# A change to a kernel

A Trainium2 kernel in Tile. Each change is traced through the code before it is run; then its result is given, and at the end why.

## The inputs

From the reference program:

~~~python
D_MODEL = 1024
BATCH = 1
SEQ = 256
DEPTH = 1
D_CONV = D_MODEL // 2
D_POOL = D_MODEL // 2
D_SC = D_MODEL // 2
CONV_A_K = 31
SC_K = 3
POOL_WINDOWS = (2, 4, 8, 16)
N_POOL_GROUPS = len(POOL_WINDOWS)
POOL_GROUP_DIM = D_POOL // N_POOL_GROUPS
POOL_OUT_DIM = D_MODEL // N_POOL_GROUPS
MAX_WINDOW = max(POOL_WINDOWS)
N_BRANCH = 3
PROJ_SPLITS = (D_CONV, 2 * D_CONV, 2 * D_CONV + D_POOL, 2 * D_CONV + D_POOL + D_SC,
               2 * D_CONV + D_POOL + 2 * D_SC, 2 * D_CONV + D_POOL + 3 * D_SC)
D_IN_PROJ = 2 * D_CONV + D_POOL + 3 * D_SC + N_BRANCH * D_MODEL
N_MEM = 256
XATTN_HEADS = 4
XATTN_HEAD_DIM = D_MODEL // XATTN_HEADS
MOE_GROUPS = 4
EXPERTS_PER_GROUP = 4
N_EXPERTS = MOE_GROUPS * EXPERTS_PER_GROUP
EXPERT_TOP_K = 2
D_EXPERT = D_MODEL // 4
EPS = 1e-6
GRID_W = 64
ATT_HEADS = 8
ATT_KV_HEADS = 2
ATT_HEAD_DIM = 64
ATT_Q_DIM = ATT_HEADS * ATT_HEAD_DIM
ATT_KV_DIM = ATT_KV_HEADS * ATT_HEAD_DIM
ATT_BLOCK = 128
ROPE_THETA = 10000.0
X_HEADS = 4
def setup_inputs(seed=0):
    out = dict(first_inputs(seed))
    for name, value in second_inputs(seed + 1).items():
        if name != "x":
            out[name + "_2"] = value
    return out
def setup_inputs(seed=0):
    import zlib
    import numpy as np
    out = dict(_drawn_inputs(seed))
    spreads = {}
    factors = {'pool_scale': 3.448,
     'norm_x_g': 8.0,
     'norm_mem_g': 3.503,
     'b_rg': 28.109,
     'b_re': 22.265,
     'q_norm_g_2': 8.0,
     'k_norm_g_2': 6.54,
     'conv_b_2': 3.912,
     'hg_lb_2': 2.778,
     'hg_out_norm_g_2': 3.006}
    for name, (base, spread) in spreads.items():
        noise = np.random.default_rng([zlib.crc32(name.encode()), seed]).standard_normal(out[name].shape)
        drawn = base * np.exp(spread * noise) if base else spread * noise
        out[name] = jnp.asarray(drawn.astype(out[name].dtype))
    for name, factor in factors.items():
        out[name] = (out[name] * factor).astype(out[name].dtype)
    return out
~~~

## The kernel

This version passes the check below. Parts that the changes do not touch are left out, as marked.

~~~python
import copy
from contextlib import ExitStack, contextmanager
import numpy as np
import concourse.bacc as bacc
import concourse.bass as bass
import concourse.tile as tile
from concourse import mybir
from concourse.bass_utils import run_bass_kernel_spmd
F32 = mybir.dt.float32
F32R = mybir.dt.float32r
U8 = mybir.dt.uint8
AF = mybir.ActivationFunctionType
# ... lines 13 to 15 left out
P = 128
T = 256
D = 1024
EPS = 1e-6
PE = ("pe", None)
# ... lines 21 to 32 left out
    def both(name, groups, turn, rows=np.arange(1024)):
# ... lines 34 to 94 left out
VOFF = {}
# ... lines 96 to 102 left out
        self.hi, self.lo, self.nk = hi, lo, nk
# ... lines 104 to 120 left out
        self.pe, self.on, self.done, self.busy = False, None, False, False
# ... lines 122 to 129 left out
class Clock:
    LAG = 0.13
    def __init__(self):
        self.free = {"pe": 0.0, "dve": 0.0, "act": 0.0, "dma": 1.7}
        self.log, self.last, self.func = {}, 0.0, None
    @staticmethod
    def span(ap):
        row = ap.ap[0][0]
        lo = ap.offset % row
        return ap.tensor.name, lo, lo + sum(s * (n - 1) for s, n in ap.ap[1:]) + 1
    def when(self, reads, writes=(), eng=None):
        t = 0.0
        for aps, every in ((reads, False), (writes, True)):
            for ap in aps:
                name, lo, hi = self.span(ap)
# ... lines 145 to 148 left out
    def issue(self, eng, cost, reads, writes, lag=0.0):
        end = max(self.free[eng], self.when(reads, writes, eng)) + cost
        self.free[eng] = end
        end += lag
        for ap in writes:
            name, lo, hi = self.span(ap)
# ... lines 155 to 157 left out
        for ap in reads:
            name, lo, hi = self.span(ap)
# ... lines 160 to 196 left out
class Net:
    BANKS, MORE = 4, 6
    HI, LO, STG = 4, 3, 6
# ... lines 200 to 206 left out
        self.V = Engine(self.c, tc.nc.vector, "dve")
        self.S = Engine(self.c, tc.nc.scalar, "act")
# ... lines 209 to 213 left out
        self.big = pool("big", 8)
# ... lines 215 to 221 left out
        self.live, self.held = [], {}
        self.pieces, off = [], 0
        for name, _, rows, cols in PLAN:
# ... lines 225 to 231 left out
    def name(self, s):
        self.uid += 1
        return f"{s}{self.uid}"
    def tile(self, pool, shape, dt, tag, bufs):
        t = pool.tile(shape, dt, tag=tag, name=self.name(tag), bufs=bufs)
        name, ring = t.tensor.name, self.rings.setdefault((id(pool), tag), [])
        if len(ring) >= bufs:
            busy = self.busy() if tag == "b" else {x.tensor.name for x in self.kept.get(tag, {}).values()}
            old = min([x for x in ring if x not in busy] or ring, key=self.c.used)
            self.c.born(name, self.c.used(old))
            ring.remove(old)
        ring.append(name)
        return t
# ... lines 245 to 259 left out
    def t8(self, dt=F32):
        return self.tile(self.big, [P, 8, T], dt, "t8", 8)
# ... lines 262 to 267 left out
    def row(self, tag, bufs=1, pool=None):
        return self.tile(pool or self.sml, [P, T], F32, tag, bufs)
    def vec(self, name, i, n=1):
        o, _ = VOFF[name]
# ... lines 272 to 278 left out
    def spawn(self, gen, prio):
        t = Task(gen, prio, self.now)
        self.tasks.append(t)
        self.tasks.sort(key=lambda x: x.prio)
        return t
# ... lines 284 to 295 left out
        at = t.at()
# ... lines 297 to 301 left out
    def wait(*ts):
        yield None, lambda: max(t.ready for t in ts) if all(t.done for t in ts) else None
# ... lines 304 to 323 left out
    def room(self, tag, bufs):
# ... lines 325 to 327 left out
    def split_weight(self, eng, n, src):
# ... lines 329 to 334 left out
        else:
            lo = self.tile(self.wsp, [P, 1024], F32R, "wlo", self.LO)[:, :w]
# ... lines 337 to 346 left out
    def cost(self, n):
        name, nk, nc, _ = self.pieces[n]
        return nk * nc / 1024 * (1.3 if name.startswith("w_e") else 2.7)
    def load(self, most=1 << 30):
        while self.n_dma < min(len(self.pieces), most):
            _, nk, nc, off = self.pieces[self.n_dma]
# ... lines 353 to 366 left out
        for _ in range(n):
# ... lines 368 to 375 left out
        at = c.when([], [out])
# ... lines 377 to 392 left out
    def need(self, t, until=None):
# ... lines 394 to 413 left out
    def drain(self, *ts):
        for t in ts:
            self.need(t)
    def bank(self, n=1):
        def free():
            if len(self.live) + n > self.banks:
                return None
            ring, busy = self.rings.get((id(self.ps), "b"), []), self.busy()
            idle = sorted(self.c.used(x) for x in ring if x not in busy)
            k = n - 1 - (8 - len(ring))
            return 0.0 if k < 0 else idle[k] if k < len(idle) else None
        yield "pe", free
        bs = [self.bank_tile() for _ in range(n)]
        return bs[0] if n == 1 else bs
    def acquire(self, tag, n, most):
        yield None, lambda: 0.0 if self.held.get(tag, 0) + n <= most else None
        self.held[tag] = self.held.get(tag, 0) + n
# ... lines 431 to 441 left out
    def unbank(self, *bs):
        for b in bs:
            self.live.remove(b.tensor.name)
    def gtile(self):
        self.banks = self.BANKS
        room = lambda: len(self.busy()) <= 6
# ... lines 448 to 454 left out
        for _ in range(n):
# ... lines 456 to 466 left out
    def take(self, name):
        nm, nk, ncol, _ = self.pieces[self.used]
# ... lines 469 to 472 left out
        hi, lo = self.whi.pop(self.used), self.wlo.pop(self.used)
# ... lines 474 to 479 left out
        at = self.c.when(aps, out)
        while at > self.now + 0.1 and self.advance():
            pass
    def mm(self, out, lhsT, rhs, start, stop):
        n = size(rhs)
        slow = rhs.dtype == F32
        self.c.issue("pe", max(0.107 if slow else 0.027, 0.0022 + n * (4 if slow else 1) / 2400.0), [lhsT, rhs], [out])
        self.nc.tensor.matmul(out, lhsT, rhs, start=start, stop=stop, skip_group_check=True)
    def transpose(self, out, in_, ident):
        self.c.issue("pe", 0.213, [in_], [out])
        self.nc.tensor.transpose(out, in_, ident)
# ... lines 491 to 493 left out
        for _ in range(npc):
# ... lines 495 to 524 left out
        for _ in range(npc):
# ... lines 526 to 544 left out
        return Act(*[self.tile(p, [P, 2, T], F32R, "ea", 6) for _ in range(2)], nk)
# ... lines 546 to 553 left out
    def split_gain(self, act, x, gain, k):
        self.S.activation(act.hi[:, k], x[:, k], AF.Copy, scale=gain)
        self.V.scalar_tensor_tensor(act.lo[:, k], x[:, k], gain, act.hi[:, k], op0=ALU.mult, op1=ALU.subtract)
# ... lines 557 to 563 left out
        self.S.activation(s, ms, AF.Abs_reciprocal_sqrt, bias=self.eps if eps is None else eps)
        return s
    def newton(self, out, ms, w, seed, eps=EPS):
        a = self.small(w)
        self.V.scalar_tensor_tensor(a, ms, eps, seed, op0=ALU.add, op1=ALU.mult)
        self.V.scalar_tensor_tensor(a, a, -0.5, seed, op0=ALU.mult, op1=ALU.mult)
        self.V.scalar_tensor_tensor(out, a, 1.5, seed, op0=ALU.add, op1=ALU.mult)
# ... lines 571 to 598 left out
    def rms(self, tiles, r, rc=None):
        b = yield from self.bank()
        for n, acc in enumerate(tiles):
# ... lines 602 to 613 left out
        self.unbank(b)
    def memory(self, mem, gname, act, r=None, rc=None):
        m, st = self.t8(), self.Sum(self, "macc")
        self.dma(self.nc.sync, m, mem)
        def parts():
# ... lines 619 to 624 left out
            if r is not None:
                for k in range(0, 8, 2):
                    st.add(m[:, k:k + 2])
                    yield
        t = self.spawn(parts(), 2)
        act.dep = [t] * 8
        return (self.rms_task(st, t, None, rc, 2), self.rms_task(st, t, r, None, 6)) if r is not None else t
    def k_proj(self, name, act, g, kT, rt, r):
        ps = self.lin(name, act)
        def ev():
            yield from self.wait(rt)
# ... lines 636 to 639 left out
    def v_proj(self, name, act, g, v, rt, rc):
        ps = self.lin_tok(name, act)
        def ev():
            yield from self.wait(rt)
# ... lines 644 to 647 left out
    def softmax(self, ps, scale, nscale):
        nb, sm, rs = [self.col(2, "smx", 16) for _ in range(3)]
        self.V.tensor_reduce(nb, ps, axis=AX.X, op=ALU.max)
        self.V.tensor_mul(nb, nb, nscale)
        p = self.t2("prob", 4, self.ph[0])
# ... lines 653 to 658 left out
        for i in range(2):
            self.V.tensor_scalar(p[:, i], p[:, i], rs[:, i:i + 1], None, op0=ALU.mult)
        return p
    def scales(self, rt, rc, by):
        sc = [self.col(2, "scl", 4) for _ in range(2)]
        def gen():
            yield from self.wait(rt)
            for t, b in zip(sc, (by, -by)):
                self.V.tensor_scalar(t, rc, b, None, op0=ALU.mult)
        return self.spawn(gen(), 0), sc
    def transpose_p(self, p):
        b = yield from self.bank()
        bt = b.rearrange("p (a t) -> p a t", a=2)
        for m in range(2):
            for i in range(2):
                self.transpose(bt[:, m, i * P:(i + 1) * P], p[:, i, m * P:(m + 1) * P], self.ident)
        pT = self.t2("probT", 2, self.ph[0])
        yield
        self.S.copy(pT, bt)
        self.unbank(b)
        return pT
    def xhead(self, h, q, kT, v, out, deps, vdep, sc):
        yield from self.wait(*deps)
        yield from self.acquire("prob", 1, 4)
        b = yield from self.bank()
# ... lines 684 to 688 left out
        p = yield from self.softmax(s, *sc)
        self.unbank(b)
# ... lines 691 to 694 left out
        b = yield from self.bank()
# ... lines 696 to 703 left out
        self.unbank(b)
    def xattn(self, name, act, rt, rc, kT, v, kdep, vdep, fill):
        out = self.new_act()
        self.warm(AF.Exp)
        sct, sc = self.scales(rt, rc, 1.0 / 16)
        def ev(q, ps):
            for s in self.PAIRS:
                self.S.copy(q[:, s], ps[:, s])
                yield
        for g in range(2):
# ... lines 714 to 716 left out
            for h in (2 * g, 2 * g + 1):
                t = self.spawn(self.xhead(h, q, kT, v, out, (qd, kdep[g], sct), vdep, sc), 1)
# ... lines 719 to 721 left out
    def consts(self):
# ... lines 723 to 743 left out
        self.ident = c[:, 0:128]
# ... lines 745 to 751 left out
    def warm_up(self):
        b = self.bank_tile()
        for _ in range(self.WARM):
            self.mm(b[:, :P], self.ones1024, self.ones1024, True, True)
        self.unbank(b)
# ... lines 757 to 760 left out
    def late_consts(self):
# ... lines 762 to 765 left out
        m32 = self.t8().rearrange("p a t -> p (a t)")[:, :7 * P].rearrange("p (l t) -> p l t", l=7)
        self.dma(nc.sync, m32, a["masks"])
        nc.gpsimd.tensor_copy(self.masks, m32)
    def router_gain(self):
        yield None, lambda: self.c.when([self.wr32])
        for k in range(8):
            self.V.tensor_scalar(self.wr[:, k], self.wr32[:, k], self.vec("norm_ffn_g", k), None, op0=ALU.mult)
# ... lines 773 to 777 left out
    def mixer(self, raw, rt, r, act, keys, values):
        V, S = self.V, self.S
# ... lines 780 to 782 left out
        def a_ev(g, ps):
            yield from self.wait(rt)
# ... lines 785 to 797 left out
        conv = self.spawn(self.conv_a(apad, a_done, aact), 5)
# ... lines 799 to 802 left out
        def c_ev(g, ps):
            s = self.t2("ev", 2)
            S.copy(s, ps[:, 0:2])
# ... lines 806 to 812 left out
        def conv_c():
            for b in range(4):
                yield from self.wait(*c_done[:b // 2 + 1])
# ... lines 816 to 818 left out
                for j in (1, 2):
                    V.scalar_tensor_tensor(cc[:, b], cpad[:, b, j:j + T], wj(j), cc[:, b],
                                           op0=ALU.mult, op1=ALU.add)
                yield
        cconv = self.spawn(conv_c(), 1)
        cact = self.new_act(4)
        ps = self.lin(w, act)
        def cb_ev(ps):
            yield from self.wait(cconv)
            for g, s in enumerate(self.PAIRS):
# ... lines 829 to 832 left out
        def gates(n=2):
# ... lines 834 to 838 left out
            for _ in range(n):
# ... lines 840 to 844 left out
        merged = [self.v4() for _ in range(2)]
        mdep = [None, None]
        def c_out(g, ps):
            yield from self.wait(g2[g][1])
# ... lines 849 to 854 left out
        bands = self.t8().rearrange("p a t -> p (a t)")[:, :1536].rearrange("p (b t) -> p b t", b=4)
        self.dma(self.nc.sync, bands, self.a["bands"])
        ps = self.lin_tok(w, act)
        u = self.ph[0].tile([P, 2, 512], F32, name="u")
        def u_ev(ps):
            for i in range(2):
                S.copy(u[:, i], ps[i])
# ... lines 862 to 864 left out
        def pool_task():
            yield from self.wait(ud)
            for g in range(2):
                b = yield from self.bank()
# ... lines 869 to 875 left out
                self.unbank(b)
                yield
        pt = self.spawn(pool_task(), 1)
        g1 = gates()
        self.need(pt)
        def p_out(g, ps, dep):
            yield from self.wait(g1[g][1], dep)
            for s in self.PAIRS:
                t = self.t2()
                for i in range(2):
                    m = s.start + i
                    V.scalar_tensor_tensor(t[:, i], ps[:, m], self.vec("pool_scale", 4 * g + m),
                                           g1[g][0][:, m], op0=ALU.mult, op1=ALU.mult)
# ... lines 889 to 891 left out
        for g in range(2):
            ps = self.gtile()
            (whi, wlo), = self.take("w_pool_grp")
            for m in range(4):
                ms, k = slice(m * P, (m + 1) * P), 2 * g + m // 2
                self.mm(ps[:, m], whi[:, ms], pact.hi[:, k], m % 2 == 0, False)
                self.mm(ps[:, m], whi[:, ms], pact.lo[:, k], False, False)
# ... lines 899 to 905 left out
        def a_out(g, ps):
            yield from self.wait(g0[g][1], mdep[g])
            ts = [self.t2("ev", 2) for _ in self.PAIRS]
# ... lines 909 to 911 left out
            for j, (t, s) in enumerate(zip(ts, self.PAIRS)):
# ... lines 913 to 915 left out
            for j, t in enumerate(ts):
# ... lines 917 to 920 left out
        self.drain(*[t for t in mact.dep[4:5]])
        return mact
    def conv_a(self, apad, done, aact):
        V, S = self.V, self.S
        acc = self.v4()
        for g in range(2):
            yield from self.wait(done[g])
# ... lines 928 to 932 left out
            for j in range(1, 31):
                for b in bs:
                    V.scalar_tensor_tensor(acc[:, b], apad[:, b, j:j + T], w(b, j), acc[:, b],
                                           op0=ALU.mult, op1=ALU.add)
# ... lines 937 to 939 left out
        b = yield from self.bank()
# ... lines 941 to 946 left out
        st = self.Sum(self, "macc")
        for s in self.PAIRS:
            st.add(acc[:, s])
        yield PE
        self.mean_bc(var, st.acc, self.ones512)
# ... lines 952 to 954 left out
        self.unbank(b)
        yield
        for i in range(4):
            V.scalar_tensor_tensor(acc[:, i], acc[:, i], self.vec("ln_a_g", i), rl, op0=ALU.mult, op1=ALU.mult)
            S.activation(acc[:, i], acc[:, i], AF.Silu, bias=self.vec("ln_a_b", i))
            yield
        for g, s in enumerate(self.PAIRS):
            self.split(aact, 2 * g, 2, acc[:, s])
            yield
    def residual(self, name, act, gname, turn=0):
        nxt = self.new_act() if gname else None
        st = self.Sum(self)
        ts = []
        def ev(g, ps):
# ... lines 969 to 976 left out
            for j in range(2):
                k = 4 * g + 2 * j
                st.add(self.x[:, k:k + 2])
                yield
        both = self.lin_both(name, act, turn) if turn else None
        for g in range(2):
            ps = next(both) if turn else self.lin(name, act)
            ts.append(self.evac(ev(g, ps), nxt, range(4 * g, 4 * g + 4)))
        return nxt, st, ts
    def rms_task(self, st, after, r, rc=None, prio=0):
        def gen():
            if after is not None:
                yield from self.wait(after)
                self.warm(AF.Abs_reciprocal_sqrt)
            yield from self.rms(st.tiles, r, rc)
        return self.spawn(gen(), prio)
    def pc(self, w):
        return self.col(2 * w, "rt", 24).rearrange("p (i e) -> p i e", i=2)
    def first_max(self, src):
        V = self.V
        b4 = lambda t: t.to_broadcast([P, 2, 4])
        mx, oh, im = self.pc(1), self.pc(4), self.pc(1)
        V.tensor_reduce(mx, src, axis=AX.X, op=ALU.max)
        V.tensor_tensor(oh, src, b4(mx), op=ALU.is_ge)
        V.tensor_mul(oh, oh, self.idx4[:, None, :].to_broadcast([P, 2, 4]))
        V.tensor_reduce(im, oh, axis=AX.X, op=ALU.max)
        V.tensor_tensor(oh, oh, b4(im), op=ALU.is_equal)
        return mx, oh
    def route(self, rc, sel):
        V, S = self.V, self.S
        bank = yield from self.bank()
        lg = bank[:, 0:40].rearrange("p (i e) -> p i e", i=2)
# ... lines 1009 to 1014 stand in the diff
        for i in range(2):
            V.scalar_tensor_tensor(l[:, i], lg[:, i], rc[:, i:i + 1], self.br, op0=ALU.mult, op1=ALU.add)
        mg, ohg = self.first_max(l[:, :, 0:4])
        yield PE
        rkp = bank[:, 64:72].rearrange("p (i g) -> p i g", i=2)
        cnt = bank[:, 72:76]
        self.mm(rkp[:, 0], self.tri, ohg[:, 0], False, True)
        self.mm(rkp[:, 1], self.ones, ohg[:, 0], False, False)
        self.mm(rkp[:, 1], self.tri, ohg[:, 1], False, True)
        for i in range(2):
            self.mm(cnt, self.ones, ohg[:, i], False, i == 1)
        eg, sg = self.pc(4), self.pc(1)
        V.tensor_sub(eg, l[:, :, 0:4], b4(mg))
        S.activation(eg, eg, AF.Exp)
        le = l[:, :, 4:20].rearrange("p i (g e) -> p i g e", g=4)
        pr = self.t1(32).rearrange("p (i g e) -> p i g e", i=2, g=4)
        for i in range(2):
            V.tensor_mul(pr[:, i], le[:, i], ohg[:, i, :, None].to_broadcast([P, 4, 4]))
        ls = self.pc(4)
        for i in range(2):
# ... lines 1035 to 1041 left out
        V.tensor_reduce(rk, rm, axis=AX.X, op=ALU.add)
        for g in range(4):
            for i in range(2):
                V.tensor_scalar(sel[:, i, g], self.iota, rk[:, i], ohg[:, i, g:g + 1],
                                op0=ALU.is_equal, op1=ALU.mult)
        self.routed = (ohg, rk)
        yield
        cm = self.pc(1)
        V.tensor_reduce(cm[:, 0], cnt, axis=AX.X, op=ALU.max)
        V.tensor_copy(self.most, cm[:, 0])
        self.unbank(bank)
        V.tensor_reduce(sg, eg, axis=AX.X, op=ALU.add)
        l2 = self.pc(4)
        V.scalar_tensor_tensor(l2, oh1, -3.0e38, ls, op0=ALU.mult, op1=ALU.add)
        _, oh2 = self.first_max(l2)
        V.tensor_add(oh1, oh1, oh2)
        V.tensor_mul(ex, ex, oh1)
        V.tensor_reduce(s2, ex, axis=AX.X, op=ALU.add)
        V.tensor_mul(s2, s2, sg)
        V.reciprocal(s2, s2)
        sv = self.col(16).rearrange("p (i e) -> p i e", i=2)
# ... lines 1063 to 1074 stand in the diff
        self.V.scalar_tensor_tensor(s, h[:, T:2 * T], sc[:, 1 + e:2 + e], s, op0=ALU.mult, op1=ALU.mult)
        yield PE
        for j in range(2):
            self.transpose(h[:, j * P:(j + 1) * P], s[:, j * P:(j + 1) * P], self.ident)
        yield
# ... lines 1080 to 1087 stand in the diff
            self.mm(h, xh[:, k], wlo, False, False)
            self.mm(h, xl[:, k], whi, False, k == nk - 1)
            k += 1
        return k
    def down_mm(self, y, ea, k, whi, wlo, first, last):
        for half in range(2):
            o, cs = y[half], slice(half * 512, (half + 1) * 512)
# ... lines 1095 to 1101 stand in the diff
        past = p.tile([P, 2, 1], F32, name="past")
# ... lines 1103 to 1112 stand in the diff
            V.tensor_sub(lo, s, hi)
            return hi, lo
        for g in range(4):
            sel = p.tile([P, 2, P], F32R, tag="osel", name=self.name("osel"))
            selT = p.tile([P, T], F32R, tag="oselT", name=self.name("oselT"))
            for i in range(2):
                V.tensor_scalar(sel[:, i], self.iota, past[:, i], ohg[:, i, g:g + 1], op0=ALU.is_equal, op1=ALU.mult)
            b = bank()
# ... lines 1121 to 1129 stand in the diff
                self.gather_split(xg[:, 0, k], xg[:, 1, k], b, k)
            y = gt().flat
            for e in range(4):
                h, k = bank(), 0
                ups, downs = loads[4 * g + e]
                for n in ups:
# ... lines 1136 to 1148 stand in the diff
                V.tensor_sub(yt[:, 1, cs], y[half], yt[:, 0, cs])
            for half in range(2):
                o = gt()
                for m in range(4):
                    for c in range(2):
                        d = (4 * half + m) * P
                        self.mm(o[:, m], yt[:, c, d:d + P], selT, c == 0 and m % 2 == 0, c == 1)
                for s in self.PAIRS:
                    k = slice(4 * half + s.start, 4 * half + s.stop)
                    V.tensor_add(self.x[:, k], self.x[:, k], o[:, s])
    def gather(self, out, xh, xl, sel, k):
        for n, (xp, i) in enumerate([(xp, i) for i in range(2) for xp in (xh, xl)]):
            self.mm(out, xp[:, i, k * P:(k + 1) * P], sel[:, i], n == 0, n == 3)
    def gather_split(self, hi, lo, ps, k):
        g = self.vec("norm_ffn_g", k)
        self.S.activation(hi, ps, AF.Copy, scale=g)
        self.V.scalar_tensor_tensor(lo, ps, g, hi, op0=ALU.mult, op1=ALU.subtract)
    def moe(self, st, xdone, fill):
        V, S = self.V, self.S
        p = self.ph[0]
        rc = self.col(2, "rc", 2)
        rt = self.rms_task(st, xdone[1], None, rc)
        xh, xl = [self.t8(F32R).rearrange("p a t -> p (a t)").rearrange("p (i d) -> p i d", i=2) for _ in range(2)]
        sel = p.tile([P, 2, 4, P], F32R, name="sel")
        sc = p.tile([P, 4, 8], F32, name="sc")
        self.most = p.tile([P, 1], mybir.dt.int32, name="most")
        def xtok():
            for half in range(2):
                yield from self.wait(xdone[half])
                for i in range(2):
                    b = yield from self.bank()
                    for j in range(4):
                        self.transpose(b[:, j * P:(j + 1) * P], self.x[:, half * 4 + j, i * P:(i + 1) * P], self.ident)
                    yield
                    cs = slice(half * 512, half * 512 + 512)
                    S.copy(xh[:, i, cs], b)
                    V.tensor_sub(xl[:, i, cs], b, xh[:, i, cs])
                    self.unbank(b)
                    yield
        def routing():
# ... lines 1189 to 1197 stand in the diff
        loads = [(of("w_e_gu", e), of("w_e_down", e)) for e in range(16)]
# ... lines 1199 to 1243 stand in the diff
            gs = slice(g * P, (g + 1) * P)
            (h,), k = self.gbanks(1), 0
            for _ in range(4):
                for wb in self.take("w_e_gu"):
                    self.settle(wb + (xgh[:, k, gs], xgl[:, k, gs]), [h])
                    k = self.up_mm(h, xgh[:, :, gs], xgl[:, :, gs], [wb], k)
                    self.run()
            ea = self.new_ea()
            t = self.groups[-1][1] = self.spawn(self.expert_hidden(h, sc[:, g], e % 4, ea), 0)
            return ea, t
        def combine(g, y, after):
            yt = self.t8(F32R).rearrange("p a t -> p (a t)").rearrange("p (c d) -> p c d", c=2)
            for j in range(2):
                cs = slice(j * 512, j * 512 + 512)
                S.copy(yt[:, 0, cs], y[j])
                V.tensor_sub(yt[:, 1, cs], y[j], yt[:, 0, cs])
                yield
            for m in range(8):
                if m % 4 == 0:
                    yield "pe", lambda: 0.0 if after is None else after.ready if after.done else None
                for c in range(2):
                    self.mm(dn[m // 2][:, m % 2], yt[:, c, m * P:(m + 1) * P], selT[:, g],
# ... lines 1266 to 1268 left out
        for e in range(16):
            (ea, t), nxt = nxt, hidden(e + 1) if e < 15 else None
# ... lines 1271 to 1277 left out
            for k in range(2):
                (whi, wlo), = self.take("w_e_down")
                self.settle((whi, wlo, ea[0][:, k], ea[1][:, k]), y)
                self.down_mm(y, ea, k, whi, wlo, e % 4 == 0 and k == 0, e % 4 == 3 and k == 1)
                self.run()
            if e % 4 == 3:
                last = own[1] = self.spawn(combine(e // 4, y, last), 0)
# ... lines 1285 to 1287 left out
    def block1(self):
        x = self.x
        self.dma(self.nc.sync, self.vecs, self.a["vecs"])
        for i, (k, n) in enumerate(((0, 2), (2, 2), (4, 4))):
# ... lines 1292 to 1294 left out
        raw, act, st, r = self.new_act(), self.new_act(), self.Sum(self), self.row("r", 2)
        def parts():
            for k in range(0, 8, 2):
# ... lines 1298 to 1300 left out
                st.add(x[:, k:k + 2])
                yield
        def start():
            yield from self.wait(rt)
            late = None
            for k in range(0, 8, 2):
                h = self.t2()
                for i in range(2):
                    self.V.scalar_tensor_tensor(h[:, i], x[:, k + i], self.vec("norm_mix_g", k + i), r,
                                                op0=ALU.mult, op1=ALU.mult)
# ... lines 1311 to 1316 left out
        pt = self.spawn(parts(), 1)
        raw.dep = [pt] * 8
        rt = self.rms_task(st, pt, r, None, 1)
        act.dep = [self.spawn(start(), 1)] * 8
        rm, rmc = self.row("rm"), self.col(2, "rmc", 1)
        vd, kd, mt, tl = [], [], [], []
        def keys(load):
# ... lines 1324 to 1328 left out
            self.spawn(self.router_gain(), 9)
            tl.extend((self.t8(), self.t8().rearrange("p a t -> p (a t)").rearrange("p (i d) -> p i d", i=2)))
# ... lines 1331 to 1336 left out
        act, st, xd = self.residual("w_o", mact, "norm_x_g", 4)
        rc = self.col(2, "rc", 2)
        rt = self.rms_task(st, xd[1], None, rc)
        self.show("x1", x)
        with self.phase("xattn", t4=2):
            o = self.xattn("w_xq", act, rt, rc, tl[1], tl[2], kd, vd, values)
            self.drain(*o.dep)
# ... lines 1344 to 1346 left out
        _, st, xd = self.residual("w_xo", o, None)
        self.show("x2", x)
        self.kT2 = self.t8()
        def fill2():
            self.kd2 = [self.k_proj("w_xkv_2", mem2, g, self.kT2, self.mt2[1], self.rm2) for g in range(2)]
        with self.phase("moe"):
            dn = self.moe(st, xd, fill2)
        return dn
    def between(self, dn):
        V, x = self.V, self.x
# ... lines 1357 to 1359 left out
        st, sg = self.Sum(self), self.Sum(self, "macc")
        r, rc, rf = self.row("r", 2), self.col(2, "rc", 2), self.row("rl")
        def first():
# ... lines 1363 to 1369 left out
            for j in range(4):
                k = 2 * j
                st.add(x[:, k:k + 2])
# ... lines 1373 to 1375 left out
            b, c = bs = yield from self.bank(2)
            self.mean_bc(b[:, :T], st.acc, self.ones1024)
            self.mean_bc(c[:, :T], sg.acc, self.ones1024)
            yield
            def mix(o, w):
                m = self.small(w)
                V.tensor_scalar(m, b[:, o:o + w], EPS, None, op0=ALU.mult)
# ... lines 1383 to 1385 left out
            self.mean_col(b[:, T:T + 2], st.acc)
# ... lines 1387 to 1391 left out
        def second():
            yield from self.wait(t)
# ... lines 1394 to 1397 left out
            self.unbank(*bs)
        def scale():
            yield from self.wait(t2)
            for k in range(8):
                V.scalar_tensor_tensor(x[:, k], x[:, k], self.vec("norm_f_g", k), rf, op0=ALU.mult, op1=ALU.mult)
                yield
        t = self.spawn(first(), 0)
        t2 = self.spawn(second(), 1)
        act.dep = [t] * 8
        self.xt = self.spawn(scale(), 8)
        return act, t, t2, r, rc
    def mixer2(self, act, rt, rct, r, rc):
        V, S = self.V, self.S
# ... lines 1411 to 1416 left out
        def bounds():
# ... lines 1418 to 1424 left out
            V.tensor_scalar(lbm, lb, -1.0, 1.0, op0=ALU.mult, op1=ALU.add)
            yield
        bt = self.spawn(bounds(), 3)
        p = self.ph[0]
        w = "w_in_2"
        f, kk, qq = [self.t8().rearrange("p (d a) t -> p d a t", d=2) for _ in range(3)]
# ... lines 1431 to 1434 left out
        def f_ev(d, ps):
            yield from self.wait(rt, bt)
# ... lines 1437 to 1440 left out
            for b in range(4):
                V.tensor_scalar(f[:, d, b], f[:, d, b], lbm[:, d, b:b + 1], lb[:, d, b:b + 1],
                                op0=ALU.mult, op1=ALU.add)
# ... lines 1444 to 1452 left out
        def a_ev(ps):
            for s in self.PAIRS:
                S.copy(qa[:, s], ps[:, s])
# ... lines 1456 to 1460 left out
        def k_ev(ps):
            yield from self.wait(rt)
# ... lines 1463 to 1467 left out
        heads = self.spawn(self.gqa(qa, ka, vt, deps, sqs, rct, rc), 2)
        deps["f"] = [self.evac(f_ev(d, self.lin(w, act))) for d in range(2)]
        deps["q"] = self.evac(mul_r(q, self.lin(w, act), AF.Silu))
        deps["hg"] = hg = self.spawn(self.hgrn(f, kk, qq, q, vt, sg, deps), 1)
        def v_ev(g, ps):
            yield from self.wait(rct)
# ... lines 1474 to 1478 left out
        def g_ev(ps):
            yield from self.wait(deps["k"])
# ... lines 1481 to 1498 left out
    def gqa(self, qa, ka, vt, deps, sqs, rt, rc):
        V, S = self.V, self.S
        rq, rk = self.v4(), self.row("rk", 1, self.ph[0])[:, None]
        self.pairs, self.mact = [], None
        def pair(b):
            yield from self.acquire("prob", 2, 4)
            bs = yield from self.bank(2)
            sc = [x.rearrange("p (a t) -> p a t", a=2) for x in bs]
            probs = []
            for j in range(2):
                rows = slice(64 * j, 64 * j + 64)
                for i in range(2):
                    self.mm(sc[j][:, i], rq[rows, b, i * P:(i + 1) * P], rk[rows, 0], i == 0, True)
            yield
            for j in range(2):
                p = yield from self.softmax(sc[j], *[t[:, :, b, j] for t in qs])
                probs.append(p)
                self.unbank(bs[j])
                yield
            yield None, lambda: 0.0 if len(deps["v"]) == 2 else None
            yield from self.wait(*deps["v"])
# ... lines 1520 to 1526 left out
            ob = yield from self.bank()
# ... lines 1528 to 1534 left out
            S.copy(qa[:, b], o)
            self.unbank(ob)
            yield None, lambda: None if self.mact is None else 0.0
            mact = self.mact
            S.copy(mact.hi[:, b], qa[:, b])
            V.tensor_sub(mact.lo[:, b], qa[:, b], mact.hi[:, b])
            mact.mark(b)
        yield from self.wait(deps["a"], rt)
        b = yield from self.bank()
# ... lines 1544 to 1548 left out
        qs = [self.col(16).rearrange("p (i b j) -> p i b j", i=2, b=4) for _ in range(2)]
        fl = [t.rearrange("p i b j -> p i (b j)") for t in qs]
        rb = rc[:, :, None].to_broadcast([P, 2, 8])
# ... lines 1552 to 1554 left out
        self.unbank(b)
# ... lines 1556 to 1558 left out
        V.tensor_scalar(fl[0], r3, 1.0 / 8, None, op0=ALU.mult)
        V.tensor_scalar(fl[1], r3, -1.0 / 8, None, op0=ALU.mult)
        yield
        swap = [i ^ 1 for i in range(32)]
        for n in range(0, 4, 2):
# ... lines 1564 to 1566 left out
            V.scalar_tensor_tensor(y, x, self.vec("q_norm_g_2", 0), self.bc(self.cos, 2), op0=ALU.mult, op1=ALU.mult)
            V.scalar_tensor_tensor(sw, sw, self.vec("q_norm_sw", 0), self.bc(self.sin, 2), op0=ALU.mult, op1=ALU.mult)
            V.tensor_add(y, y, sw)
            yield
        yield from self.wait(deps["k"])
        sq = self.t2("sq", 2)[:, 0]
        S.activation(sq, ka, AF.Square)
        b = yield from self.bank()
# ... lines 1575 to 1578 left out
        self.unbank(b)
        V.scalar_tensor_tensor(ka, ka, self.vec("k_norm_g_2", 0), rr, op0=ALU.mult, op1=ALU.mult)
# ... lines 1581 to 1585 left out
        self.pairs = [self.spawn(pair(b), 2) for b in range(4)]
    def hgrn(self, f, kk, qq, q, vt, sg, deps):
        V, S = self.V, self.S
        flat = lambda t: t.rearrange("p a t -> p (a t)")
        yield from self.wait(*deps["f"], deps["q"])
# ... lines 1591 to 1593 left out
        at = self.t8().rearrange("p (i n) t -> p i n t", i=2)
# ... lines 1595 to 1606 left out
        def prod(lhs, rhs):
            b = yield from self.bank()
# ... lines 1609 to 1613 left out
        for i in range(2):
            b, bt = yield from prod(lambda n: ds(xs, n, i), lambda n: ds(flat(q), n, i))
            yield
            S.copy(at[:, i, :, i * P:(i + 1) * P], bt)
            self.unbank(b)
        gv = f.rearrange("p d a t -> p d (a t)")
        ga = self.ph[0].tile([P, 2, 512], F32, name="ga")
        def mix(h):
            xs = self.t4()
            S.copy(halves(xs, h)[0], halves(kf, h)[0])
            S.copy(halves(xs, h)[1], halves(kb, h)[1])
# ... lines 1625 to 1627 left out
        for n_, h in enumerate(LEVELS):
# ... lines 1629 to 1631 left out
            bch = lambda ap: ap[:, :, None].to_broadcast([P, nb, h])
# ... lines 1633 to 1647 left out
            for i in range(2):
                dst, (b, bt) = at[:, i, :, i * P:(i + 1) * P], banks[i]
                if h < 32:
                    V.copy_predicated(dst, self.masks[:, n_, None, :].to_broadcast([P, 4, P]), bt)
                else:
                    for j in range(P // h):
                        c = (j ^ 1) * h
                        S.copy(dst[j * h:(j + 1) * h, :, c:c + h], bt[j * h:(j + 1) * h, :, c:c + h])
                self.unbank(b)
            yield
        for si in range(2):
# ... lines 1659 to 1661 left out
            S.copy(at[:, si, :, (1 - si) * P:(2 - si) * P], bt)
            self.unbank(b)
        yield None, lambda: None if self.mact is None else 0.0
        mact = self.mact
        def tail(n):
            bb = yield from self.bank()
# ... lines 1668 to 1677 left out
            self.unbank(bb)
            mb = yield from self.bank()
# ... lines 1680 to 1682 left out
            self.unbank(mb)
            V.scalar_tensor_tensor(o, o, self.vec("hg_out_norm_g_2", 0), rr, op0=ALU.mult, op1=ALU.mult)
            self.split(mact, 4 + n, 2, o)
        yield from self.wait(*deps["v"], self.sgd)
        self.tails = [self.spawn(tail(n), 1) for n in (0, 2)]
    def squared(self, st, y, banks, gname):
        V, S = self.V, self.S
# ... lines 1690 to 1692 left out
        for k, b in banks:
            st.add(b, keep="acc" if k == 6 else "sq" if k == 4 and len(banks) == 2 else None)
            yield
            for i in range(2):
                if end:
                    V.tensor_scalar(y[:, k + i], b[:, i], self.vec(gname, k + i), None, op0=ALU.mult)
# ... lines 1699 to 1701 left out
    def lin_post(self, name, act, gname, gnext, fill=None, col=False, together=False):
        y, st = self.t8(), self.Sum(self, "macc")
# ... lines 1704 to 1708 left out
    def post(self, y, st, after, gnext, fill=None, col=False):
        V, x = self.V, self.x
# ... lines 1711 to 1715 left out
        def fin():
            yield from self.wait(rt, after)
# ... lines 1718 to 1763 left out
    def ffn(self, act, rt, r):
        V, S = self.V, self.S
        def hidden(i, ps, ea):
            yield from self.wait(rt)
# ... lines 1768 to 1786 left out
        def group(i):
            ps = self.lin("w_up_2", act)
            ea = self.new_act(2)
# ... lines 1790 to 1793 left out
        for i in range(0, 22, 2):
            if i < 18:
                ahead.append(group(i + 4))
            ea = ahead.pop(0)
# ... lines 1798 to 1801 left out
        y, st = self.t8(), self.Sum(self, "macc")
# ... lines 1803 to 1806 left out
    def block2(self, dn, out):
# ... lines 1808 to 1822 left out
        with self.phase("xattn2", t4=2):
            o = self.xattn("w_xq_2", act, rt, rc, self.kT2, v, self.kd2, vd, fill)
            self.drain(*o.dep)
        act, rt, r = self.lin_post("w_xo_2", o, "post_x_g_2", "pre_ffn_g_2")
        self.show("x6", self.x)
        with self.phase("ffn", t4=2, pad=2, padw=258):
            y, st, t = self.ffn(act, rt, r)
# ... lines 1830 to 1910 left out
~~~

## The check

Each version is built for the chip and then run in the instruction-level simulator with its race detector on. The run must end, and the outputs must be finite and agree with the reference within bounds. A version can fail by a data race, a semaphore race, a deadlock, NaN or inf, wrong values, a read of memory that it has not written, or a refusal by the build. The simulator fills memory that was never written with NaN and refuses most reads of bytes that still belong to an earlier tile. Tile gives a tile its slot at its first write; tiles of one tag take their slots in the order in which the code first writes them, while other ready work may be reordered; a deadlock over slots is found when the kernel is built.

## Change 1, to the kernel above

~~~diff
--- before.py
+++ after.py
@@ -1009,6 +1009,8 @@
         for k in range(8):
             for i in range(2):
                 self.mm(lg[:, i], self.x[:, k, i * P:(i + 1) * P], self.wr[:, k], i == 0 and k == 0, k == 7)
+            if k % 2 and k < 7:
+                yield PE
         l = self.t1(40).rearrange("p (i e) -> p i e", i=2)
         b4 = lambda t: t.to_broadcast([P, 2, 4])
         yield
@@ -1063,12 +1065,14 @@
         V.tensor_copy(sv[:, :, 0:1], rc[:, :, None])
         V.tensor_mul(sv[:, :, 1:5], ex, b4(s2))
         self.sv = sv
-    def slot_scalars(self, out, bank, sel, g):
-        o = bank[:, g * 8:g * 8 + 5]
-        for i in range(2):
-            self.mm(o, sel[:, i].bitcast(F32), self.sv[:, i, 0:5], i == 0 and g == 0, i == 1)
-        self.V.tensor_copy(out, o)
-        self.V.tensor_scalar(out[:, 1:5], out[:, 1:5], out[:, 0:1], None, op0=ALU.mult)
+    def slot_scalars(self, out, bank, sels):
+        n = len(sels)
+        b = bank[:, :8 * n].rearrange("p (g e) -> p g e", g=n)[:, :, 0:5]
+        for g, sel in enumerate(sels):
+            for i in range(2):
+                self.mm(b[:, g], sel[:, i].bitcast(F32), self.sv[:, i, 0:5], i == 0 and g == 0, i == 1)
+        self.V.tensor_copy(out[:, :, 0:5], b)
+        self.V.tensor_mul(out[:, :, 1:5], out[:, :, 1:5], out[:, :, 0:1].to_broadcast([P, n, 4]))
     def expert_hidden(self, h, sc, e, ea):
         s = self.tile(self.ph[0], [P, T], F32, "hs", 2)
         self.S.activation(s, h[:, 0:T], AF.Silu, scale=sc[:, 0:1])
@@ -1080,8 +1084,8 @@
         hv = h[:, :T].rearrange("p (j t) -> p j t", j=2)
         self.S.copy(ea[0], hv)
         self.V.tensor_sub(ea[1], hv, ea[0])
-    def new_ea(self):
-        return [self.tile(self.ph[0], [P, 2, P], F32R, "mea", 4) for _ in range(2)]
+    def new_ea(self, bufs=4):
+        return [self.tile(self.ph[0], [P, 2, P], F32R, "mea", bufs) for _ in range(2)]
     def up_mm(self, h, xh, xl, wb, k, nk=8):
         for whi, wlo in wb:
             self.mm(h, xh[:, k], whi, k == 0, False)
@@ -1095,7 +1099,7 @@
             self.mm(o, ea[0][:, k], whi[:, cs], first, False)
             self.mm(o, ea[0][:, k], wlo[:, cs], False, False)
             self.mm(o, ea[1][:, k], whi[:, cs], False, last)
-    def overflow(self, xh, xl, loads):
+    def overflow(self, xh, xl, loads, room):
         V, S = self.V, self.S
         p = self.ph[0]
         ohg, rk = self.routed
@@ -1103,10 +1107,13 @@
         V.tensor_scalar(past, rk, float(-P), None, op0=ALU.add)
         bank = lambda: self.ps.tile([P, 512], F32, tag="b", name=self.name("b_"))
         gt = lambda: Group([bank() for _ in range(2)])
+        st, hl, xg, yt = [t.rearrange("p a t -> p (a t)") for t in room]
+        xg = xg.rearrange("p (c k t) -> p c k t", c=2, k=8)
+        yt = yt.rearrange("p (c d) -> p c d", c=2)
+        turn = [0]
         def load(n):
-            s = p.tile([P, 1024], F32, tag="ost", name=self.name("ost"))
-            hi = p.tile([P, 1024], F32R, tag="ohi", name=self.name("ohi"))
-            lo = p.tile([P, 1024], F32R, tag="olo", name=self.name("olo"))
+            turn[0] ^= 1024
+            s, hi, lo = st[:, turn[0]:turn[0] + 1024], hl[:, :1024], hl[:, 1024:]
             off = self.pieces[n][3]
             self.nc.sync.dma_start(s, self.a["wstream"][off:off + P * 1024].rearrange("(p w) -> p w", p=P))
             S.copy(hi, s)
@@ -1121,9 +1128,9 @@
             for i in range(2):
                 self.transpose(b[:, i * P:(i + 1) * P], sel[:, i].bitcast(F32), self.ident)
             S.copy(selT, b[:, :T])
-            sc = p.tile([P, 8], F32, tag="osc", name=self.name("osc"))[:, 0:5]
-            self.slot_scalars(sc, bank(), sel, 0)
-            xg = p.tile([P, 2, 8, P], F32R, tag="oxg", name=self.name("oxg"))
+            sc = p.tile([P, 1, 8], F32, tag="osc", name=self.name("osc"))
+            self.slot_scalars(sc, bank(), [sel])
+            sc = sc[:, 0, 0:5]
             for k in range(8):
                 b = bank()[:, :P]
                 self.gather(b, xh, xl, sel, k)
@@ -1136,13 +1143,12 @@
                     hi, lo = load(n)
                     k = self.up_mm(h, xg[:, 0], xg[:, 1], [(hi[:, c * 512:(c + 1) * 512], lo[:, c * 512:(c + 1) * 512])
                                                            for c in range(2)], k)
-                ea = self.new_ea()
+                ea = self.new_ea(2)
                 for _ in self.expert_hidden(h, sc, e, ea):
                     pass
                 for k in range(2):
                     hi, lo = load(downs[k])
                     self.down_mm(y, ea, k, hi, lo, e == 0 and k == 0, e == 3 and k == 1)
-            yt = p.tile([P, 2, 1024], F32R, tag="oy", name=self.name("oy"))
             for half in range(2):
                 cs = slice(half * 512, half * 512 + 512)
                 S.copy(yt[:, 0, cs], y[half])
@@ -1189,9 +1195,36 @@
             yield from self.wait(rt)
             yield from self.route(rc, sel)
         xt, ro = self.spawn(xtok(), 1), self.spawn(routing(), 0)
+        selT = p.tile([P, 4, T], F32R, name="selT")
+        xgh, xgl = [p.tile([P, 8, 4 * P], F32R, name=n) for n in ("xgh", "xgl")]
+        def scalars():
+            yield from self.wait(ro)
+            b = yield from self.bank()
+            self.slot_scalars(sc, b, [sel[:, :, g] for g in range(4)])
+            self.unbank(b)
+        def selt():
+            yield from self.wait(ro)
+            for j in range(2):
+                b = yield from self.bank()
+                for g in range(2):
+                    for i in range(2):
+                        self.transpose(b[:, g * T + i * P:g * T + (i + 1) * P], sel[:, i, 2 * j + g].bitcast(F32),
+                                       self.ident)
+                yield
+                S.copy(selT[:, 2 * j:2 * j + 2], b.rearrange("p (g t) -> p g t", g=2))
+                self.unbank(b)
+        def gathers(k):
+            yield from self.wait(ro, xt)
+            b = yield from self.bank()
+            self.gather(b, xh, xl, sel.rearrange("p i g s -> p i (g s)"), k)
+            yield
+            self.gather_split(xgh[:, k], xgl[:, k], b, k)
+            self.unbank(b)
+        gd = [self.spawn(gathers(k), 1) for k in range(8)]
+        sct, sT = self.spawn(scalars(), 2), self.spawn(selt(), 3)
         self.warm(AF.Exp)
         fill()
-        self.drain(ro, xt)
+        self.drain(ro, xt, *gd, sct, sT)
         while self.tasks:
             self.need(self.tasks[0])
         of = lambda nm, e: [i for i, x in enumerate(PLAN) if x[:2] == (nm, e)]
@@ -1199,45 +1232,18 @@
         ET = mybir.EngineType
         most = self.nc.values_load(self.most[0:1, 0:1], engines=[ET.PE, ET.Activation, ET.DVE, ET.SP],
                                    min_val=0, max_val=T)
+        room = [self.t8()] + [self.t8(F32R) for _ in range(3)]
         clock = copy.deepcopy(self.c.__dict__)
         with self.phase("ovf"):
             with self.tc.If(most > P):
-                self.overflow(xh, xl, loads)
+                self.overflow(xh, xl, loads, room)
         self.c.__dict__.update(clock)
         self.lend(self.LEND)
         with self.phase("moe1"):
-            return self.experts(xh, xl, sel, sc)
-    def experts(self, xh, xl, sel, sc):
+            return self.experts(xgh, xgl, sc, selT)
+    def experts(self, xgh, xgl, sc, selT):
         V, S = self.V, self.S
-        p = self.ph[0]
-        selT = p.tile([P, 4, T], F32R, name="selT")
-        xgh, xgl = [p.tile([P, 8, 4 * P], F32R, name=n) for n in ("xgh", "xgl")]
-        def scalars():
-            b = yield from self.bank()
-            for g in range(4):
-                self.slot_scalars(sc[:, g, 0:5], b, sel[:, :, g], g)
-            self.unbank(b)
-        def selt():
-            for j in range(2):
-                b = yield from self.bank()
-                for g in range(2):
-                    for i in range(2):
-                        self.transpose(b[:, g * T + i * P:g * T + (i + 1) * P], sel[:, i, 2 * j + g].bitcast(F32),
-                                       self.ident)
-                yield
-                S.copy(selT[:, 2 * j:2 * j + 2], b.rearrange("p (g t) -> p g t", g=2))
-                self.unbank(b)
-        def gathers(k):
-            b = yield from self.bank()
-            self.gather(b, xh, xl, sel.rearrange("p i g s -> p i (g s)"), k)
-            yield
-            self.gather_split(xgh[:, k], xgl[:, k], b, k)
-            self.unbank(b)
-        gd = [self.spawn(gathers(k), 1) for k in range(8)]
-        sct = self.spawn(scalars(), 2)
-        sT = self.spawn(selt(), 3)
         self.warm(AF.Silu)
-        self.drain(*gd, sct, sT)
         dn = [self.bank_now().rearrange("p (a t) -> p a t", a=2) for _ in range(4)]
         def hidden(e):
             g = e // 4
~~~

### Trace

1. Hunks.
- `route`: `yield PE` after k = 1, 3, 5 of the `lg` accumulation.
- `slot_scalars`: all groups in one call; a strided PSUM view `b`, one copy, one broadcast `tensor_mul`.
- `new_ea(bufs=4)`: tag "mea" gets a parameter.
- `overflow`: takes `room`, four "t8" tiles, in place of tags ost, ohi, olo, oxg, oy.
- `overflow`: `osc` becomes [P,1,8]; `new_ea(2)`.
- `moe`: `selT`, `xgh`, `xgl` and the tasks `scalars`, `selt`, `gathers` move ahead of `fill()` and the `If`.
- `moe`: `room` allocated before `tc.If(most > P)`.
- `experts`: loses those tasks and its drain.

2. Yields in `route`. Can another task disturb the open group? `bank()` puts the bank in `self.live` until `self.unbank(bank)`, so other tasks get other tiles. The only start is `i == 0 and k == 0`. At k = 0, i = 1 columns 20:40 have clear bits and are overwritten; k = 1..7 add. The Trainium skill, PSUM — Partial Sum Buffer, says a start clears the bits only in the bank that holds its output, so matmuls interleaved into other banks leave `lg` intact.

3. `slot_scalars` with n = 4. `bank[:, :32]` viewed as [P,4,8], sliced to 0:5, gives columns 0:5, 8:13, 16:21, 24:29.
- g = 0, i = 0: start, clears the bank's bits, writes 0:5. i = 1 adds.
- g = 1: no start, bits clear at 8:13, overwrites, then adds.
- g = 3: likewise at 24:29.
`tensor_copy(out[:, :, 0:5], b)` reads exactly the 20 written columns; 5:8 of each group are skipped. `tensor_mul` has all operands in SBUF `sc`, starting at partition 0, shapes [P,4,4]. It reads column 0 and writes 1:5, with no partial overlap. `expert_hidden` gets `sc[:, g]` and reads `sc[:, 0:1]` and `sc[:, 1 + e:2 + e]`, at most column 4. Columns 5:8 stay unread. With n = 1, `sel` is [P,2,P] and `sc[:, 0, 0:5]` restores the old [P,5] view.

4. Moved tasks and their writers. `scalars` reads `sel` and `self.sv`; both are written in `route`, whose last line is `self.sv = sv`. `yield from self.wait(ro)` holds tracing until `ro` is done, so the reads follow the writes. `selt` has the same guard. `gathers` reads `xh`, `xl`, written by `xtok`, behind `self.wait(ro, xt)`. `self.drain(ro, xt, *gd, sct, sT)` replaces the removed drain, so all writes of `xgh`, `xgl`, `sc`, `selT` are traced before `experts`.

5. Does the overflow block alter what the moved tasks read? It writes `past`, its own `sel`/`selT`, `sc`, hs and "mea" tiles, PSUM banks, `room` and `self.x`. The gathers read `xh`, `xl`, `sel`, none of which it writes. Moving them ahead of the `If` leaves their values equal.

6. PSUM banks at the `If`. Each moved task ends in `unbank`, and all are drained before the block. While `fill()` takes groups through `lin`, the tasks obey `len(self.live) + n > self.banks` with BANKS = 4 and the `idle` test against the ring of 8. Each task holds one bank and frees it without needing a second, so no cycle forms among them. Inside `overflow` the bank demand is as before: `y` two banks, `h` one, `o` two.

7. `load(n)`. `turn[0] ^= 1024` gives 1024, 0, 1024, ... within `st` of 8 x 256 = 2048 fp32 columns, in bounds. `hi` is `hl[:, :1024]`, `lo` is `hl[:, 1024:]`, both F32R because `room[1]` is `t8(F32R)`. The DMA goes fp32 to the F32 tile `room[0]`, so no cast is asked of the sync queue. Load 2 overwrites `hi` after the matmuls of load 1 are traced: `up_mm` follows each `load` directly, as does `down_mm`. Tile tracks that write-after-read on the tile and inserts the semaphore. The old tags ohi/olo also served one load at a time in trace order.

8. `xg` is [P,2,8,128] = 2048 columns; `yt` is [P,2,1024] = 2048. For g = 0 all 16 `xg` blocks are written by `gather_split` before `up_mm`; `yt` both halves before the `o` matmuls. For g = 1..3 the same tile is rewritten after the earlier reads. Every read of a `room` tile inside the block has a writer earlier in the block, so none meets NaN.

9. Slots of tag "t8", 8 bufs. Live at the `If`: `xh`, `xl` (read in `overflow`), `self.kT2` (written by `fill2`, read in block 2), and the four `room` tiles: 7. `self.x` and `mem2` come from lines left out; `new_act` is left out too. If `mem2` took two t8 slots, its last read is the `k_proj` matmuls in `fill()`, ahead of the `If`, so they can be released. If `self.x` were one t8 tile the count is 8, still within bufs. `act` of the cross-attention and `o` were last read by `w_xq` and `w_xo`. The printed lines give a count that fits.

10. Room tiles are created outside the `If` and first written inside. The slot is given at first write, at build time, for either branch. Outside the block nothing reads them. Whether the builder accepts an allocation in that position is not shown by printed lines. After the block `xh`, `xl` and `room` have no reader, so `combine`'s `yt = self.t8(F32R)` finds free slots.

11. `new_ea(2)`. One call takes two "mea" tiles, filling both slots. For e = 0, `expert_hidden` writes them and `down_mm` at k = 0, 1 reads them; e = 1 needs the slots only after those reads, which depend on loads that do not need "mea". No cycle. Does bufs 2 clash with bufs 4 in `experts`? The calls run under `phase("ovf")` and `phase("moe1")`, and use `self.ph[0]`; the body of `phase` is left out, though the removed tiles in `experts` were sized for that pool separately, which points to a pool per phase.

12. SBUF space. The moe phase gains `selT` 4 x 256 x 4 = 4096 B and `xgh`, `xgl` 8 x 512 x 4 = 16384 B each: 36864 B. The ovf phase loses ost, ohi, olo (4096 B each), oxg and oy (8192 B each), and two "mea" slots (2048 B): 30720 B per buffer. Net at the ovf phase is about +6144 B if those tags had one buffer. The moe1 total is unchanged, as the same 36864 B were already there. In ovf what remains is osel 1 KiB, oselT 1 KiB, hs 2 KiB, mea 2 KiB and small tiles, against moe1's mea 4 KiB plus hs 2 KiB and whatever `self.lend` grants. The two peaks are close to equal. The full total cannot be formed from the printed lines.

13. Is the block executed? `most > P` needs over 128 of 256 tokens in one group; `b_rg` is scaled by 28.109, so this is plausible. Steps 7, 8 and 11 cover that path.

14. Weighing. No certain fault appears. The riskiest new accesses are the reuse of `hl` across loads, ordered by Tile's tracking with `up_mm` traced right after `load(n)`, and the four `room` slots, which bring t8 to 7 or 8 of 8. Possible failures, in order met: SBUF space at ovf or a slot deadlock at build. The forecast is a pass.

Verdict before the run: it passes the check (chance of passing: 66 in 100).

### Result

The version passed the check.

## Why change 1 passed

A near version deadlocked:

~~~text
DeadlockException: Deadlock detected!
Tile o584_4161 (needed by I-4144, BassTileConditionalBlock from kernel.py::1237) is waiting for a slot of tag 't8' of pool 'big' (bufs=8); only 3 of that tag's slots are held (by t8505_3650, t8507_3655, t8508_3656), but this control-flow block can't start until as many are free as its body uses.
If the tiles on a line above must be live at the same time, raise bufs= for their tag or give some of them another tag.
  line 1911, in kernel: with tile.TileContext(nc) as tc:
~~~

From that version to this one:

~~~diff
--- before.py
+++ after.py
@@ -1100,5 +1100,5 @@
             self.mm(o, ea[0][:, k], wlo[:, cs], False, False)
             self.mm(o, ea[1][:, k], whi[:, cs], False, last)
-    def overflow(self, xh, xl, loads):
+    def overflow(self, xh, xl, loads, room):
         V, S = self.V, self.S
         p = self.ph[0]
@@ -1108,9 +1108,11 @@
         bank = lambda: self.ps.tile([P, 512], F32, tag="b", name=self.name("b_"))
         gt = lambda: Group([bank() for _ in range(2)])
-        wide = lambda dt: self.big.tile([P, 8, T], dt, tag="t8", name=self.name("o"), bufs=8)
+        st, hl, xg, yt = [t.rearrange("p a t -> p (a t)") for t in room]
+        xg = xg.rearrange("p (c k t) -> p c k t", c=2, k=8)
+        yt = yt.rearrange("p (c d) -> p c d", c=2)
+        turn = [0]
         def load(n):
-            s = wide(F32).rearrange("p a t -> p (a t)")[:, :1024]
-            hl = wide(F32R).rearrange("p a t -> p (a t)")
-            hi, lo = hl[:, :1024], hl[:, 1024:]
+            turn[0] ^= 1024
+            s, hi, lo = st[:, turn[0]:turn[0] + 1024], hl[:, :1024], hl[:, 1024:]
             off = self.pieces[n][3]
             self.nc.sync.dma_start(s, self.a["wstream"][off:off + P * 1024].rearrange("(p w) -> p w", p=P))
@@ -1130,5 +1132,4 @@
             self.slot_scalars(sc, bank(), [sel])
             sc = sc[:, 0, 0:5]
-            xg = wide(F32R).rearrange("p a t -> p (a t)").rearrange("p (c k t) -> p c k t", c=2, k=8)
             for k in range(8):
                 b = bank()[:, :P]
@@ -1149,5 +1150,4 @@
                     hi, lo = load(downs[k])
                     self.down_mm(y, ea, k, hi, lo, e == 0 and k == 0, e == 3 and k == 1)
-            yt = wide(F32R).rearrange("p a t -> p (a t)").rearrange("p (c d) -> p c d", c=2)
             for half in range(2):
                 cs = slice(half * 512, half * 512 + 512)
@@ -1233,8 +1233,9 @@
         most = self.nc.values_load(self.most[0:1, 0:1], engines=[ET.PE, ET.Activation, ET.DVE, ET.SP],
                                    min_val=0, max_val=T)
+        room = [self.t8()] + [self.t8(F32R) for _ in range(3)]
         clock = copy.deepcopy(self.c.__dict__)
         with self.phase("ovf"):
             with self.tc.If(most > P):
-                self.overflow(xh, xl, loads)
+                self.overflow(xh, xl, loads, room)
         self.c.__dict__.update(clock)
         self.lend(self.LEND)
~~~

The weak point is the slot demand on tag "t8" (bufs=8) at `tc.If(most > P)`. The rule, as the near version's message puts it for its block: this control-flow block can't start until as many slots of the tag are free as its body uses; the count below takes `xh` and `xl`, which the block reads, once, among the held.

That version called `wide(...)` inside `overflow`: twice in each `load(n)`, and once each for `xg` and `yt` per group. With 4 groups of 4 experts, the `downs` loads alone make 32 calls and 64 tiles. The message does not give the body's slot count, but that count exceeds the free slots: the message shows 3 held outside (t8505_3650, t8507_3655, t8508_3656), leaving 5. These are likely `self.kT2`, `xh` and `xl`; the message does not name them. The block itself reads `xh` and `xl`, so they cannot be released before it starts. The build found the deadlock, so no program existed.

The line that prevents this is `room = [self.t8()] + [self.t8(F32R) for _ in range(3)]`, placed ahead of the `If`. The demand is fixed at four tiles: 3 + 4 = 7 of 8. The block reuses them in place: `turn[0] ^= 1024` alternates the halves of `st`, and `hl` is rewritten only after `up_mm` or `down_mm` of the previous load is traced. A chip run of this version: not run.

The trace in hindsight. Step 9 decided it: three held plus four `room` tiles, 7 of 8, matching the count of three holders in the near message. It did not state the control-flow rule; step 10 left the builder's acceptance open, and the pass settles it.

Step 12 holds in "The moe1 total is unchanged": `selT`, `xgh`, `xgl` (36864 B) are now allocated in the moe phase, which encloses moe1, and `experts` still reads them there. Its "close to equal" rested on left-out `phase` and `lend`.

Steps 6, 9 (`self.x`, `mem2`) and 11 (a pool per phase) also rested on left-out lines or a guess. The pass settles SBUF space, t8 slots and the "mea" bufs. It does not show whether `most > P` held (step 13), so execution of `overflow` is unconfirmed.

To carry over. When a `tc.If` body takes tiles of a tag that also has live tiles outside it which the body does not use, add the slots held at the block's start to the further slots the body takes and compare with `bufs`. Tiles allocated per loop trip inside the body can need more slots than are free; a fixed set made before the block bounds the count.
